# A change to a kernel

A Trainium2 kernel in raw Bass. Each change is traced through the code before it is run; then its result is given, and at the end why.

## The inputs

From the reference program:

~~~python
D_MODEL = 1024
BATCH = 1
SEQ = 256
DEPTH = 1
D_FF = 2816
HEAD_DIM = 64
NSA_HEADS = 8
NSA_KV_GROUPS = 2
NSA_HPG = NSA_HEADS // NSA_KV_GROUPS
CMP_BLOCK = 32
CMP_STRIDE = 16
CMP_HIDDEN = 256
SEL_BLOCK = 64
SEL_TOP_N = 16
SEL_Q_BLOCK = 64
WINDOW = 512
WIN_Q_BLOCK = 128
FOX_HEADS = 8
FOX_Q_BLOCK = 128
MEM_LEN = 256
MEM_HEADS = 4
MEM_HEAD_DIM = D_MODEL // MEM_HEADS
NUM_BUCKETS = 32
MAX_DISTANCE = 128
RMS_EPS = 1e-6
NEG_INF = -1e30
FORCE_BONUS = 1e4
NSA_Q = NSA_HEADS * HEAD_DIM
NSA_KV = NSA_KV_GROUPS * HEAD_DIM
FOX_W = FOX_HEADS * HEAD_DIM
IN_SPLITS = (NSA_Q, NSA_KV, NSA_KV, NSA_KV, NSA_KV, NSA_KV, NSA_KV, 3 * NSA_HEADS,
             FOX_W, FOX_W, FOX_W, FOX_HEADS, D_MODEL, D_MODEL)
IN_WIDTH = NSA_Q + 6 * NSA_KV + 3 * NSA_HEADS + 3 * FOX_W + FOX_HEADS + 2 * D_MODEL
DEPTH_2 = 2
N_A_LAYERS = DEPTH_2 // 2
N_B_LAYERS = DEPTH_2 - N_A_LAYERS
RWKV_HEADS = D_MODEL // HEAD_DIM
GN_EPS = 64e-5
N_Q_HEADS = D_MODEL // HEAD_DIM
N_KV_HEADS = 2
def setup_inputs(seed=0):
    out = dict(first_inputs(seed))
    for name, value in second_inputs(seed + 1).items():
        if name != "x":
            out[name + "_2"] = value
    return out
def setup_inputs(seed=0):
    import zlib
    import numpy as np
    out = dict(_drawn_inputs(seed))
    spreads = {}
    factors = {'ffn1_norm': 4.266,
     'mix_norm': 4.044,
     'cmp_pos_k': 4.257,
     'mem_q_norm': 8.0,
     'mem_kv_norm': 8.0,
     'ffn2_norm': 5.422,
     'ln_mix_2': 2.677,
     'a_w1_2': 8.0,
     'a_w2_2': 8.0,
     'a_gn_g_2': 5.337,
     'a_gn_b_2': 4.672,
     'kv_norm_2': 8.0,
     'k_gain_2': 8.0,
     'b_q_gain_2': 8.0,
     'b_sinks_2': 45.44}
    for name, (base, spread) in spreads.items():
        noise = np.random.default_rng([zlib.crc32(name.encode()), seed]).standard_normal(out[name].shape)
        drawn = base * np.exp(spread * noise) if base else spread * noise
        out[name] = __import__('jax').numpy.asarray(drawn.astype(out[name].dtype))
    for name, factor in factors.items():
        out[name] = (out[name] * factor).astype(out[name].dtype)
    return out
~~~

## The kernel

This version passes the check below. Parts that the changes do not touch are left out, as marked.

~~~python
from contextlib import ExitStack
import numpy as np
import concourse.bass as bass
from concourse import mybir
P = 128
SEQ = 256
TT = SEQ // P
D = 1024
KC = D // P
HD = 64
D_FF = 2816
D_FF2 = 4 * D
HEADS = 8
GROUPS = 2
HPG = HEADS // GROUPS
CMP_STRIDE, CMP_BLOCK = 16, 32
NCMP = SEQ // CMP_STRIDE - 1
# ... lines 18 to 35 left out
ACT = mybir.ActivationFunctionType
AX = mybir.AxisListType.X
SECTIONS = [
    ("ffn1", 3 * D_FF // 256), ("mix", 11), ("cmp", 4), ("gates", 8), ("up", 4), ("mixout", 4),
    ("memk", 4), ("memv", 4), ("memq", 4), ("memo", 4), ("ffn2", 3 * D_FF // 256),
    ("r", 4), ("k", 4), ("v", 4), ("lora", 2), ("wo", 4), ("mlp1", 32), ("kv", 1), ("wq", 4),
    ("wo2", 4), ("mlp2", 32),
]
FIRST = {}
_at = 0
for _name, _n in SECTIONS:
# ... lines 47 to 53 stand in the diff
    ("ln_mix0", 8), ("ln_mix1", 8), ("ln_mlp0", 8), ("ln_mlp1", 8), ("kv_norm", 8), ("mu", 48),
    ("w0", 8), ("a0", 8), ("k_k", 8), ("k_a", 8), ("r_k", 8), ("b_forget", 1), ("k_gain", 1),
    ("q_gain", 1), ("pos_k", 16), ("pos_v", 16), ("cmp_k_w2", 128), ("cmp_v_w2", 128),
    ("misc_w", 256), ("g1_tail", 256),
]
CONST = [
    ("ident", 128), ("causal", 256), ("dist", 256), ("head_sum", 128), ("head_back", 1024),
    ("cmp_valid", 2), ("gram_mask", 64), ("minus_head", 1024),
]
ROWS = [("final_norm", D), ("gn_g", D), ("gn_b", D), ("sinks", 16)]
def offsets(table):
    out, at = {}, 0
# ... lines 66 to 75 left out
    def one(self, n=1):
        self.total += n
        return self.handle, n
    def at(self, k):
        assert self.base + k > 0
        return self.handle, self.base + k
# ... lines 82 to 93 left out
def build(nc, a, out, stop=None):
    ctx = ExitStack()
    with ctx:
# ... lines 97 to 103 left out
        def sb(stack, name, shape, dtype=F32):
            return stack.enter_context(nc.sbuf_tensor(name, shape, dtype))
        def pair(stack, name, shape):
            return tuple(sb(stack, f"{name}_{part}{nc.next_id()}", shape, F32R) for part in ("hi", "lo"))
# ... lines 108 to 110 left out
        e.sig, e.sb, e.stage, e.pair = sig, sb, stage, pair
# ... lines 112 to 115 left out
        e.const = sb(ctx, "const_sb", [P, CONST_N])
        e.small = sb(ctx, "small_sb", [P, SMALL_N])
        e.stat = sb(ctx, "stat", [P, 8])
        e.ps = ctx.enter_context(nc.psum_tensor("ps", [P, 8, 512], F32))
        e.loaded = [Signal(ctx.enter_context(nc.semaphore(f"tile_loaded{i}"))) for i in range(RING)]
        e.tile_hi = Signal(ctx.enter_context(nc.semaphore("tile_hi_ready")))
        e.tile_lo = Signal(ctx.enter_context(nc.semaphore("tile_lo_ready")))
        e.tile_done = Signal(ctx.enter_context(nc.semaphore("tile_done")))
        e.f_dram = nc.dram_tensor("f_dram", [8, 512], F32, kind="Internal").ap()
# ... lines 125 to 152 left out
def const(e, name):
    lo, hi = CONST_AT[name]
    return e.const[:, lo:hi]
def place_in_cut(g):
    return g - sum(r < g for r in RAW)
def feed(e, sp, upto):
    last = min(TILES, upto + RING)
    while e.issued < last:
        g = e.issued
        former = g - RING
        if former in RAW:
            multiplied(e, sp, former)
        elif former >= 0:
            sp.wait_ge(e.tile_lo.handle, 2 * place_in_cut(former) + 2)
        sp.dma_start(e.ring[:, g % RING, :], e.a.stream[g]).then_inc(e.loaded[g % RING].handle, 16)
        e.issued += 1
def multiplied(e, eng, g, half=1):
    eng.wait_ge(e.tile_done.handle, 2 * g + half + 1)
# ... lines 171 to 173 left out
    tile, before = CUT[n // 2], n - SPLIT
# ... lines 175 to 178 left out
def rests_before(e, dve, g):
    rests_after(e, dve, 2 * g - 1)
def heads_after(e, act, done):
    while may_split(e.hi_issued, done):
        n = e.hi_issued
        tile, before = CUT[n // 2], n - SPLIT
# ... lines 185 to 188 left out
        act.activation(e.w_hi[:, n % SPLIT, :], e.ring[:, tile % RING, span(n % 2, HALF)],
                       ACT.Copy).then_inc(e.tile_hi.handle, 1)
        e.hi_issued += 1
def rests_after(e, dve, done):
    while may_split(e.lo_issued, done):
        n = e.lo_issued
        dve.wait_ge(e.tile_hi.handle, n + 1)
        dve.tensor_tensor(e.w_lo[:, n % SPLIT, :], e.ring[:, CUT[n // 2] % RING, span(n % 2, HALF)],
                          e.w_hi[:, n % SPLIT, :].bitcast(F32), ALU.subtract).then_inc(e.tile_lo.handle, 1)
        e.lo_issued += 1
def split_before(e, eng, g):
    (heads_before if eng is e.nc.scalar else rests_before)(e, eng, g)
def tile_after(e, eng, g):
    split_before(e, eng, g + 1)
    multiplied(e, eng, g)
def arrived(e, pe, g, half):
    n = 2 * place_in_cut(g) + half
    pe.wait_ge(e.tile_lo.handle, n + 1)
    return e.w_hi[:, n % SPLIT, :], e.w_lo[:, n % SPLIT, :]
def chunks_of(pair):
    return tuple(part.rearrange("p (k n) -> p k n", k=KC) for part in pair)
def arrived_raw(e, pe, g):
    pe.wait_ge(e.loaded[g % RING].handle, 16 * (g // RING + 1))
    return e.ring[:, g % RING, :]
# ... lines 213 to 215 left out
def product(pe, out, left, right, start, stop):
    pe.matmul(out, left[0], right[0], start=start, stop=False)
    pe.matmul(out, left[0], right[1], start=False, stop=False)
    return pe.matmul(out, left[1], right[0], start=False, stop=stop)
def cut(pair, *index):
    return tuple(part[index] for part in pair)
ALL = slice(None)
def span(n, width):
    return slice(n * width, (n + 1) * width)
def col_to_T(e, pe, g, src, bank):
    for m in range(2):
        w = chunks_of(arrived(e, pe, g, m))
        for k in range(KC):
            mm = product(pe, e.ps[:, bank, span(m, SEQ)], cut(w, ALL, k, ALL), cut(src, ALL, k, ALL),
                         k == 0, k == KC - 1)
        mm.then_inc(*e.tile_done.one())
def col_to_natural(e, pe, g, src, bank):
# ... lines 233 to 239 left out
    mm.then_inc(*e.tile_done.one(2))
def row_to_natural(e, pe, g, src, k0, bank0, first, last):
    for k in range(2):
# ... lines 243 to 247 left out
        mm.then_inc(*e.tile_done.one())
def add_residual(e, dve, bank0, scale):
    for t in range(TT):
        for half in range(2):
# ... lines 252 to 257 left out
def split_scaled(e, act, dve, factor, dst, tmp, whole=None):
    turned, scaled, headed = e.sig("x_turned"), e.sig("x_scaled"), e.sig("x_hi_ready")
    def place(n):
        t, half = n // 2, n % 2
        return ALL, slice(4 * half, 4 * half + 4), span(t, P)
    if act is not None:
        for n in range(4):
            act.wait_ge(*scaled.at(n + 1))
            act.activation(dst[0][place(n)], tmp[:, n], ACT.Copy).then_inc(*headed.one())
# ... lines 267 to 275 left out
def norm_stage(e, gain, src=None, dst=None, plain=False):
    e.stage()
    nc = e.nc
    src = e.x if src is None else src
# ... lines 280 to 283 left out
    with nc.Block() as block, ExitStack() as stack:
# ... lines 285 to 287 left out
        def _(act):
            for t in range(TT):
                act.activation(xn[:, t, :], src[:, t, :], ACT.Square,
                               accum_out=e.stat[:, t:t + 1]).then_inc(*squares.one())
            act.wait_ge(*mean.at(1))
            act.activation(e.stat[:, 4:6], e.stat[:, 2:4], ACT.Sqrt).then_inc(*root.one())
            heads_after(e, act, e.tile_done.total)
            if not plain:
                split_scaled(e, act, None, factor, dst, tmp)
# ... lines 297 to 317 left out
        def _(pe):
            for n in range(4):
                t, half = n // 2, n % 2
                if half == 0:
                    pe.wait_ge(*normed.at(t + 1))
                for k in range(4):
                    tr = pe.transpose(e.ps[:, n, span(k, P)], xn[:, t, span(4 * half + k, P)], const(e, "ident"))
                tr.then_inc(*turned.one())
def ffn_stage(e, section, gain, width, gated):
    with ExitStack() as stack:
        hT = e.pair(stack, "hT", [P, KC, SEQ])
        norm_stage(e, gain, None, hT)
        ffn_products(e, section, hT, width, gated)
def ffn_products(e, section, hT, width, gated):
# ... lines 332 to 335 left out
    g0 = FIRST[section]
# ... lines 337 to 343 left out
    with nc.Block() as block, ExitStack() as stack:
        hid = e.pair(stack, "hidden", [P, depth * 2, SEQ])
        whole = e.sb(stack, f"hidden_whole{nc.next_id()}", [P, 2, 2 * SEQ])
# ... lines 347 to 351 left out
        def _(sp):
            feed(e, sp, g0 + per * steps)
# ... lines 354 to 368 left out
        def _(act):
            for j in range(steps):
# ... lines 371 to 377 left out
                act.activation(slot(hid[0], j), whole[:, j % 2, :], ACT.Copy).then_inc(*hi_ready.one())
# ... lines 379 to 383 left out
        def _(dve):
            for j in range(steps):
# ... lines 386 to 395 left out
                dve.tensor_tensor(slot(hid[1], j), whole[:, j % 2, :], slot(hid[0], j).bitcast(F32),
                                  ALU.subtract).then_inc(*hidden_ready.one())
# ... lines 398 to 402 left out
def project_stage(e, jobs, extra=None):
# ... lines 404 to 410 left out
    def evacuate_all(eng, kind):
        for n, (g, _, _, who, evacuate) in enumerate(jobs):
            split_before(e, eng, g + 1)
            if who == kind:
                multiplied(e, eng, g)
                evacuate(eng, e.ps[:, n % 8, :]).then_inc(*by[kind].one())
    with nc.Block() as block:
        @block.sync
        def _(sp):
            feed(e, sp, jobs[-1][0] + 1)
        @block.tensor
        def _(pe):
            for n, (g, product, src, _, _) in enumerate(jobs):
                if n >= 8:
                    pe.wait_ge(*by[jobs[n - 8][3]].at(order[n - 8]))
                product(e, pe, g, src, n % 8)
        @block.scalar
        def _(act):
            evacuate_all(act, "scalar")
        @block.vector
        def _(dve):
            evacuate_all(dve, "vector")
def out_stage(e, section, src):
    e.stage()
    g0 = FIRST[section]
    with e.nc.Block() as block:
        @block.sync
        def _(sp):
            feed(e, sp, g0 + 4)
        @block.tensor
        def _(pe):
            for i in range(4):
                row_to_natural(e, pe, g0 + i, src, 2 * i, 0, i == 0, i == 3)
        @block.scalar
        def _(act):
            for i in range(4):
                heads_before(e, act, g0 + i + 1)
        @block.vector
        def _(dve):
            for i in range(4):
                tile_after(e, dve, g0 + i)
            add_residual(e, dve, 0, 1.0)
def load_stage(e):
    e.stage()
    nc = e.nc
    loaded, shared, stored, back, table_done, cmp_done, copied, flipped = (
        e.sig(x) for x in ("load0", "shared_loaded", "load1", "load2", "bias_row_ready", "cmp_bias_ready", "bias_row_copied",
                           "bias_flipped"))
    with nc.Block() as block, ExitStack() as stack:
        buckets = e.sb(stack, "bucket_sb", [BUCKETS + 1, 1024])
        table = e.sb(stack, "table_sb", [BUCKETS + 1, HEADS])
        flip = e.sb(stack, "flip_sb", [P, P])
        row = e.sb(stack, "bias_row", [HEADS, 512])
        backwards = e.sb(stack, "bias_backwards", [P, HEADS, SEQ])
        @block.sync
        def _(sp):
            a = e.a
            sp.dma_start(buckets[:, :], e.a.buckets).then_inc(*loaded.one(16))
            sp.dma_start(table[:, :], e.a.table).then_inc(*loaded.one(16))
            sp.dma_start(flip[:, :], e.a.flip).then_inc(*loaded.one(16))
            sp.dma_start(e.x[:, :, :], a.x.rearrange("(t p) d -> p t d", p=P)).then_inc(*shared.one(16))
# ... lines 472 to 482 stand in the diff
            pe.matmul(e.ps[0:HEADS, 0, :], table[:, :], buckets[:, 512:1024], start=True,
                      stop=True).then_inc(*table_done.one())
            for t in range(TT):
                for c in range(NCMP):
                    at = t * P - CMP_STRIDE * c - (CMP_BLOCK - 1) + 255
                    n = (t * NCMP + c) * HEADS
                    mm = pe.matmul(e.ps[:, 1, n:n + HEADS], buckets[:, at:at + P], table[:, :], start=True, stop=True)
            mm.then_inc(*cmp_done.one())
            pe.wait_ge(*back.at(16))
            for b in range(4):
                pe.matmul(e.ps[:, 4 + b, :], flip[:, :], backwards[:, 2 * b:2 * b + 2, :].rearrange("p h n -> p (h n)"),
                          start=True, stop=True).then_inc(*flipped.one())
        @block.vector
        def _(dve):
            dve.wait_ge(*table_done.at(1))
            dve.tensor_copy(row[:, :], e.ps[0:HEADS, 0, :]).then_inc(*copied.one())
            dve.wait_ge(*cmp_done.at(1))
            for t in range(TT):
                n = NCMP * HEADS
                dve.tensor_copy(e.cmp_bias[:, t], e.ps[:, 1, t * n:(t + 1) * n].rearrange("p (c h) -> p h c", h=HEADS))
            for b in range(4):
                dve.wait_ge(*flipped.at(b + 1))
                dve.tensor_copy(e.bias[:, 2 * b:2 * b + 2, :].rearrange("p h n -> p (h n)"), e.ps[:, 4 + b, :])
def store_stage(e):
    e.stage()
    stored = e.sig("stored")
    with e.nc.Block() as block:
        @block.sync
        def _(sp):
            sp.dma_start(e.out.rearrange("(t p) d -> p t d", p=P), e.x[:, :, :]).then_inc(*stored.one(16))
            sp.wait_ge(*stored.at(16))
def final_norm_stage(e):
# ... lines 515 to 518 left out
    with nc.Block() as block, ExitStack() as stack:
        row = e.sb(stack, "final_row", [P, D])
        scratch = e.sb(stack, "final_squares", [P, TT, D])
        @block.sync
        def _(sp):
            sp.dma_start(row[:, :], e.a.rows[:, slice(*ROWS_AT["final_norm"])]).then_inc(*row_loaded.one(16))
        @block.scalar
        def _(act):
            for t in range(TT):
                act.activation(scratch[:, t, :], e.x[:, t, :], ACT.Square,
                               accum_out=e.stat[:, t:t + 1]).then_inc(*squares.one())
            act.wait_ge(*mean.at(1))
            act.activation(e.stat[:, 4:6], e.stat[:, 2:4], ACT.Sqrt).then_inc(*root.one())
# ... lines 532 to 546 left out
def attention_stage(e, units, fillers=(), hT=None, wide=False):
# ... lines 548 to 556 left out
    with nc.Block() as block, ExitStack() as stack:
# ... lines 558 to 567 left out
            def _(sp):
                feed(e, sp, last_tile + 1)
        @block.tensor
        def _(pe):
            for step in range(n + 3):
                if step < n:
# ... lines 574 to 576 left out
                    units[step].scores(pe, [e.ps[:, b + i, :].rearrange("p (l n) -> p l n", l=2)
                                            for i in range(2)]).then_inc(*scores_ready.one())
                if step < len(fillers):
                    if step >= 1:
                        pe.wait_ge(*filled.at(step))
                    col_to_T(e, pe, fillers[step][0], hT, 7)
                u = step - 2
                if 0 <= u < n:
                    blocks = units[u].keys // P
                    pe.wait_ge(*weights_ready.at(u + 1))
                    if u >= 1:
                        pe.wait_ge(*copied.at(u))
                    for lane in range(4):
                        for kb in range(blocks):
                            at = (lane * blocks + kb) * P
                            tr = pe.transpose(e.ps[:, 4 + at // 512, at % 512:at % 512 + P],
                                              s[:, u % DEPTH, lane, kb * P:(kb + 1) * P], const(e, "ident"))
                    tr.then_inc(*turned.one())
                u = step - 3
                if 0 <= u < n:
                    pe.wait_ge(*copied.at(u + 1))
                    if u >= 1:
                        pe.wait_ge(*stored.at(u))
# ... lines 600 to 605 left out
        def _(act):
            for step in range(n + 2):
# ... lines 608 to 616 left out
                if step < len(fillers):
                    g, dst = fillers[step]
                    tile_after(e, act, g)
                    act.activation(dst, e.ps[:, 7, :], ACT.Copy).then_inc(*filled.one())
                u = step - 2
                if u >= 0:
# ... lines 623 to 626 left out
                    src = e.ps[:, 4:6, :].rearrange("p b n -> p (b n)")[:, 0:width]
                    act.activation(pT[:, u % 2, 0:width], src, ACT.Copy).then_inc(*copied.one())
        @block.vector
        def _(dve):
            link = Chain(dve, dve_chain)
            for step in range(n + 3):
                if step < n:
                    dve.wait_ge(*scores_ready.at(step + 1))
# ... lines 635 to 655 left out
                if 0 <= u < n:
# ... lines 657 to 670 left out
                    x.then_inc(*weights_ready.one())
                u = step - 3
                if 0 <= u < n:
                    dve.wait_ge(*values_ready.at(2 * (u + 1)))
                    units[u].store(link, out_ap(u)).then_inc(*stored.one())
def mixer_section(e, stop):
    nc = e.nc
    with ExitStack() as stack:
        m = Parts()
        m.hT = e.pair(stack, "hT", [P, KC, SEQ])
        norm_stage(e, "mix_norm", None, m.hT)
        m.pairs_kv = [e.sb(stack, f"cmp_in{n}", [P, GROUPS, SEQ]) for n in range(2)]
# ... lines 683 to 688 left out
        m.gate = e.sb(stack, "gate_nsa", [P, TT, 3, HEADS])
        m.forget = e.sb(stack, "forget", [P, 6, SEQ])
        m.o_nsa = e.pair(stack, "o_nsa", [P, 4, SEQ])
        m.o_fox = e.pair(stack, "o_fox", [P, 4, SEQ])
        m.ab = e.sb(stack, "gates_ab", [P, 2 * KC, SEQ])
        m.pcT = e.sb(stack, "cmp_weightsT", [NCMP, HEADS, SEQ])
        m.vc = e.sb(stack, "cmp_v", [NCMP, GROUPS, HD])
        mixer_projections(e, m)
        misc_stage(e, m)
        if stop == "mixer.proj":
            return
        compress_stage(e, m)
        if stop == "mixer.cmp":
            return
# ... lines 703 to 709 stand in the diff
        out_stage(e, "mixout", m.hT)
def mixer_projections(e, m):
    g = FIRST["mix"]
    flat = lambda v: v.rearrange("p m n -> p (m n)")
    def to_pairs(act, bank):
        for kind in range(2):
            for group in range(GROUPS):
                src = bank[group * HD:(group + 1) * HD, kind * SEQ:(kind + 1) * SEQ]
                act.activation(m.pairs_kv[kind][0:HD, group, :], src, ACT.Copy)
                last = act.activation(m.pairs_kv[kind][HD:P, group, 0:SEQ - 1], src[:, 1:SEQ], ACT.Copy)
        return last
    def copy_to(dst, scale=1.0):
        return lambda act, bank: act.activation(dst, bank, ACT.Copy, scale=scale)
# ... lines 723 to 725 left out
    project_stage(e, [
        (g, col_to_T, m.hT, "scalar", to_pairs),
        (g + 1, col_to_T, m.hT, "scalar", copy_to(flat(m.q[:, 0:2, :]), s)),
        (g + 2, col_to_T, m.hT, "scalar", copy_to(flat(m.q[:, 2:4, :]), s)),
        (g + 3, col_to_T, m.hT, "scalar", copy_to(flat(m.ksw[:, :, :]))),
        (g + 4, col_to_natural, m.hT, "vector", natural_to(m.vsw[:, :, :])),
        (g + 5, col_to_T, m.hT, "scalar", copy_to(flat(m.qf[:, 0:2, :]), s)),
        (g + 6, col_to_T, m.hT, "scalar", copy_to(flat(m.qf[:, 2:4, :]), s)),
        (g + 7, col_to_T, m.hT, "scalar", copy_to(flat(m.kf[:, 0:2, :]))),
        (g + 8, col_to_T, m.hT, "scalar", copy_to(flat(m.kf[:, 2:4, :]))),
        (g + 9, col_to_natural, m.hT, "vector", natural_to(m.vf[:, :, 0:256])),
        (g + 10, col_to_natural, m.hT, "vector", natural_to(m.vf[:, :, 256:512])),
    ])
def misc_stage(e, m):
    e.stage()
    nc = e.nc
    gates_done, natural_ready, logits_done, z_ready, exp_done, ln_ready, ln_done, chain, act_chain = (
# ... lines 743 to 746 left out
    with nc.Block() as block, ExitStack() as stack:
        natural = e.sb(stack, "forget_natural", [P, TT, HEADS])
        @block.tensor
        def _(pe):
            for t in range(TT):
                for k in range(KC):
                    for part in range(2):
                        mm = pe.matmul(e.ps[:, 1, span(t, 32)], m.hT[part][:, k, span(t, P)].bitcast(F32), w[:, k, :],
# ... lines 755 to 757 left out
            for t in range(TT):
                tr = pe.transpose(e.ps[0:HEADS, 0, span(t, P)], natural[:, t, :], const(e, "ident"))
            tr.then_inc(*logits_done.one())
        @block.vector
        def _(dve):
# ... lines 763 to 766 left out
            dve.tensor_copy(natural[:, :, :], both[:, :, 24:32])
            dve.tensor_copy(m.gate[:, :, :, :].rearrange("p t c h -> p t (c h)"), both[:, :, 0:24]).then_inc(*natural_ready.one())
            dve.wait_ge(*logits_done.at(1))
            dve.tensor_scalar(z, e.ps[0:HEADS, 0, 0:SEQ], small(e, "b_forget")[0:HEADS, :], None,
                              ALU.add).then_inc(*z_ready.one())
            dve.wait_ge(*exp_done.at(1))
            dve.tensor_scalar(work, work, 1.0, None, ALU.add).then_inc(*ln_ready.one())
            dve.wait_ge(*ln_done.at(1))
            link.done(dve.scalar_tensor_tensor(out=ls, in0=z, scalar=0.0, in1=ln, op0=ALU.min, op1=ALU.subtract))
            dve.tensor_tensor_scan(cum, ones, ls, 0.0, ALU.mult, ALU.add)
        @block.scalar
        def _(act):
            link = Chain(act, act_chain)
            act.wait_ge(*natural_ready.at(1))
            gate = m.gate[:, :, :, :].rearrange("p t c h -> p (t c h)")
            act.activation(gate, gate, ACT.Sigmoid)
            act.wait_ge(*z_ready.at(1))
            link.done(act.activation(work, z, ACT.Abs))
# ... lines 785 to 827 stand in the diff
                                   w2v[:, mt, :], start=(mt == 0), stop=(mt == 1))
            mm.then_inc(*vc_done.one())
            pe.wait_ge(*kc_copied.at(1))
            for t in range(TT):
                for i in range(HPG):
                    for g in range(GROUPS):
                        at = (t * HPG + i) * NCMP
                        mm = pe.matmul(e.ps[:, 6 + g, at:at + NCMP], m.q[g * HD:(g + 1) * HD, i, t * P:(t + 1) * P],
                                       kcT[g * HD:(g + 1) * HD, :], start=True, stop=True)
            mm.then_inc(*scores_done.one())
            pe.wait_ge(*weights_ready.at(1))
            for t in range(TT):
                for h in range(HEADS):
                    tr = pe.transpose(e.ps[0:NCMP, h // 2, (h % 2) * SEQ + t * P:(h % 2) * SEQ + (t + 1) * P],
                                      pc[:, t, h, :], const(e, "ident"))
            tr.then_inc(*turned.one())
# ... lines 844 to 860 stand in the diff
            for kind in range(2):
                pos = small(e, "pos_k" if kind == 0 else "pos_v")
# ... lines 863 to 877 stand in the diff
            dve.wait_ge(*vc_done.at(1))
            dve.tensor_copy(m.vc[:, :, :].rearrange("p g d -> p (g d)"), e.ps[0:NCMP, 5, 0:P])
            dve.wait_ge(*scores_done.at(1))
            n = HPG * NCMP
            for g in range(GROUPS):
                for t in range(TT):
                    x = dve.tensor_tensor(pc[:, t, g * HPG:(g + 1) * HPG, :].rearrange("p h c -> p (h c)"),
                                          e.ps[:, 6 + g, t * n:(t + 1) * n],
                                          e.cmp_bias[:, t, g * HPG:(g + 1) * HPG, :].rearrange("p h c -> p (h c)"), ALU.add)
            link.done(x)
            rows = pc[:, :, :, :].rearrange("p t h c -> p (t h) c")
            over = lambda v: v.unsqueeze(2).to_broadcast([P, TT * HEADS, NCMP])
            link.done(dve.tensor_reduce(st[:, 0, :], rows, AX, ALU.max))
            dve.tensor_tensor(rows, rows, over(st[:, 0, :]), ALU.subtract).then_inc(*sub_ready.one())
            dve.wait_ge(*exp_done.at(1))
            link.done(dve.tensor_reduce(st[:, 1, :], rows, AX, ALU.add))
            link.done(dve.reciprocal(st[:, 2, :], st[:, 1, :]))
            for t in range(TT):
                x = dve.scalar_tensor_tensor(out=st[:, 3, t * HEADS:(t + 1) * HEADS], in0=m.gate[:, t, 0, :],
                                             scalar=const(e, "cmp_valid")[:, t:t + 1],
                                             in1=st[:, 2, t * HEADS:(t + 1) * HEADS], op0=ALU.mult, op1=ALU.mult)
            link.done(x)
            dve.tensor_tensor(rows, rows, over(st[:, 3, :]), ALU.mult).then_inc(*weights_ready.one())
# ... lines 901 to 907 stand in the diff
        for kind in range(2):
            for g in range(GROUPS):
                mm = pe.matmul(banks[g][:, kind, 0:keys], m.q[g * HD:(g + 1) * HD, i, t * P:(t + 1) * P],
                               m.ksw[g * HD:(g + 1) * HD, kind, 0:keys], start=True, stop=True)
        return mm
    def combine(dve, banks, s):
        for g in range(GROUPS):
            x = dve.tensor_tensor(s[:, 2 * g:2 * g + 2], banks[g],
                                  e.bias[:, g * HPG + i, cols].unsqueeze(1).to_broadcast([P, 2, keys]), ALU.add)
        return x
    def values(pe, pT, out):
        lasts = []
        for g in range(GROUPS):
            dst = out[g * HD:(g + 1) * HD, 0:P]
            for kind in range(2):
                for kb in range(t + 1):
                    at = kind * P + g * HD
                    pe.matmul(dst, m.vsw[:, kb, at:at + HD], pT[:, 2 * g + kind, kb, :],
                              start=(kind == 0 and kb == 0), stop=False)
            lasts.append(pe.matmul(dst, m.vc[:, g, :], m.pcT[:, g * HPG + i, t * P:(t + 1) * P],
                                   start=False, stop=True))
        return lasts
    def store(link, out):
        return store_pair(link, cut(m.o_nsa, ALL, i, span(t, P)), out[:, 0:P])
    gate = m.gate[:, t, 1:3, :].rearrange("p k (g i) -> p g k i", g=GROUPS)[:, :, :, i]
    return Unit(keys=keys, scores=scores, combine=combine, values=values, store=store, sink=None, gate=gate)
def fox_unit(e, m, t, j):
    keys, cols = keys_of(t)
    minus = const(e, "minus_head").rearrange("p (h n) -> p h n", h=HEADS)
    def scores(pe, banks):
        for cc in range(2):
            for par in range(2):
                pair = 2 * j + cc
                dst = banks[par][:, cc, 0:keys]
                pe.matmul(dst, m.qf[par * HD:(par + 1) * HD, pair, t * P:(t + 1) * P],
                          m.kf[par * HD:(par + 1) * HD, pair, 0:keys], start=True, stop=False)
# ... lines 944 to 965 left out
def up_stage(e, m):
    e.stage()
    nc = e.nc
    g0 = FIRST["up"]
    sig_done, y_done, headed, chain = (e.sig(x) for x in ("sigmoid_done", "y_done", "x_hi_ready", "dve_step"))
    flat = lambda v: v.rearrange("p m n -> p (m n)")
    with nc.Block() as block, ExitStack() as stack:
# ... lines 973 to 975 left out
        def _(sp):
            feed(e, sp, g0 + 4)
        @block.scalar
        def _(act):
            heads_before(e, act, g0 + 1)
            for n in range(4):
                for half in range(2):
                    v = flat(m.ab[:, 8 * half + 2 * n:8 * half + 2 * n + 2, :])
                    act.activation(v, v, ACT.Sigmoid).then_inc(*sig_done.one())
            for n in range(4):
                heads_before(e, act, g0 + n + 1)
                act.wait_ge(*y_done.at(n + 1))
                act.activation(flat(m.hT[0][:, 2 * n:2 * n + 2, :]), y[:, n % 2, :], ACT.Copy).then_inc(*headed.one())
        @block.tensor
        def _(pe):
            for n in range(4):
                if n >= 2:
                    pe.wait_ge(*y_done.at(n - 1))
                for mt in range(2):
# ... lines 995 to 999 left out
                    mm.then_inc(*e.tile_done.one())
# ... lines 1001 to 1017 left out
def memory_section(e, stop):
    nc = e.nc
    with ExitStack() as stack:
# ... lines 1021 to 1023 left out
        om, memT, hT = (e.pair(stack, name, [P, KC, SEQ]) for name in ("o_mem", "memT", "hT"))
# ... lines 1025 to 1030 left out
        def natural(n):
# ... lines 1032 to 1042 left out
        def _(sp):
            sp.dma_start(mem[:, :, :], e.a.mem.rearrange("(t p) d -> p t d", p=P)).then_inc(*loaded.one(16))
            sp.wait_ge(*loaded.at(16))
# ... lines 1046 to 1083 left out
        w.before, w.bT, w.kmT = big(stack, "before", "bT", "kmT")
# ... lines 1085 to 1101 left out
def rwkv_projections(e, w):
# ... lines 1103 to 1112 left out
    with nc.Block() as block:
        @block.sync
        def _(sp):
            sp.dma_start(w.g2_tail[:, :], e.a.g2_tail).then_inc(*tail_loaded.one(16))
            feed(e, sp, g_lora + 2)
        @block.vector
        def _(dve):
# ... lines 1120 to 1125 left out
            def rest(n):
                dve.wait_ge(*headed.at(n + 1))
                dve.tensor_tensor(w.mixed[n % 2][1][:, :, :], xs[n][:, :, :],
                                  w.mixed[n % 2][0][:, :, :].bitcast(F32), ALU.subtract).then_inc(*split.one())
# ... lines 1130 to 1146 left out
        def _(pe):
# ... lines 1148 to 1171 left out
            mm.then_inc(*e.tile_done.one(2))
# ... lines 1173 to 1189 left out
            mm.then_inc(*e.tile_done.one(2))
        @block.scalar
        def _(act):
            def head(n):
# ... lines 1194 to 1196 left out
                act.activation(w.mixed[n % 2][0][:, :, :], xs[n][:, :, :], ACT.Copy).then_inc(*headed.one())
# ... lines 1198 to 1213 left out
            act.activation(w.hid[64:P, 0, :], e.ps[64:P, 5, 0:SEQ], ACT.Copy).then_inc(*lora_hidden.one())
# ... lines 1215 to 1229 left out
def rwkv_prepare(e, w):
# ... lines 1231 to 1238 left out
    before, cum, ep, em = w.before, w.cum, w.ep, w.em
# ... lines 1240 to 1246 left out
    with nc.Block() as block, ExitStack() as stack:
        inv = e.sb(stack, "kk_inverse", [RH, 2, SEQ])
        @block.vector
        def _(dve):
# ... lines 1251 to 1267 left out
            dve.tensor_tensor(all2(before), all2(cum), all2(w.ldT), ALU.subtract).then_inc(*prev_ready.one())
# ... lines 1269 to 1284 left out
        def _(act):
            act.wait_ge(*kk_ready.at(1))
            act.activation(sq, w.bT[:, :, :], ACT.Square).then_inc(*squared.one())
            act.wait_ge(*sums_done.at(1))
            act.activation(inv[:, 0, :], e.ps[0:RH, 0, 0:SEQ], ACT.Sqrt).then_inc(*root.one())
            act.wait_ge(*cum_ready.at(1))
            act.activation(all2(ep), all2(cum), ACT.Exp).then_inc(*exps.one())
            act.activation(all2(em), all2(cum), ACT.Exp, scale=-1.0).then_inc(*exps.one())
            act.wait_ge(*prev_ready.at(1))
            act.activation(all2(before), all2(before), ACT.Exp).then_inc(*exps.one())
# ... lines 1295 to 1326 left out
def rwkv_grams(e, w):
# ... lines 1328 to 1330 left out
    k_done, b_done, turned, copied = (e.sig(x) for x in ("gram_k_done", "gram_b_done", "bk_turned", "bk_copied"))
    read = e.sig("gram_read")
    stored = e.sig("load1")
    mask = const(e, "gram_mask").unsqueeze(1).to_broadcast([P, PAIRS, 2 * C])
    with nc.Block() as block:
        @block.tensor
        def _(pe):
# ... lines 1338 to 1348 left out
            for n in range(8):
                src = (w.bT, w.kmT)[n // 4]
# ... lines 1351 to 1353 left out
                for k in range(4):
                    tr = pe.transpose(e.ps[:, bank, k * P:(k + 1) * P], src[:, 4 * half + k, t * P:(t + 1) * P], const(e, "ident"))
                tr.then_inc(*turned.one())
        @block.vector
        def _(dve):
            for dst, bank0, done in ((v.gram_b, 4, b_done), (v.gram_k, 0, k_done)):
                dve.wait_ge(*done.at(8))
                for b in range(TT):
                    for par in range(2):
                        dve.tensor_tensor(dst[:, b, par * PAIRS:(par + 1) * PAIRS, :],
                                          e.ps[:, bank0 + 2 * b + par, :].rearrange("p (h n) -> p h n", n=2 * C),
                                          mask, ALU.mult).then_inc(*read.one())
        @block.scalar
        def _(act):
            for n in range(8):
                dst = (v.b_nat, v.k_nat)[n // 4]
                t, half = (n % 4) // 2, n % 2
                act.wait_ge(*turned.at(n + 1))
                act.activation(dst[:, t, half * 512:(half + 1) * 512], e.ps[:, 4 + n if n < 4 else n - 4, :], ACT.Copy)
        @block.sync
        def _(sp):
            sp.wait_ge(*read.at(4))
            for ch in range(NCH):
                q, b = ch % 4, ch // 4
                sp.dma_start(e.n_dram[ch].rearrange("h j i -> j h i"),
                             v.gram_b[q * C:(q + 1) * C, b, :, 0:C]).then_inc(*stored.one(16))
            sp.wait_ge(*stored.at(16 * NCH))
def rwkv_inverse(e, w):
    e.stage()
    v = rwkv_views(w)
    loaded, solved, stored, back, chain = (e.sig(x) for x in ("load0", "inverse_ready", "load1", "load2", "dve_step"))
    with e.nc.Block() as block:
        @block.sync
        def _(sp):
            sp.dma_start(v.n.rearrange("p j i -> p (j i)"), e.n_dram.rearrange("c h j i -> (c h) (j i)")).then_inc(*loaded.one(16))
            sp.wait_ge(*solved.at(1))
            sp.dma_start(e.t_dram.rearrange("c h j i -> (c h) (j i)"), v.inv.rearrange("p j i -> p (j i)")).then_inc(*stored.one(16))
            sp.wait_ge(*stored.at(16))
            for ch in range(NCH):
                q, b = ch % 4, ch // 4
                sp.dma_start(v.invT[q * C:(q + 1) * C, b, :, :],
                             e.t_dram[ch].rearrange("h j i -> j h i")).then_inc(*back.one(16))
            sp.wait_ge(*back.at(16 * NCH))
# ... lines 1397 to 1414 left out
    both = lambda name: (e.sig(name + "_even"), e.sig(name + "_odd"))
    z_ready, z_done, chain, loaded = (e.sig(x) for x in ("state_ready", "state_done", "dve_step", "load0"))
    w_done, w_copied, u_done, u_copied, y_done, y_copied = (
        both(x) for x in ("rhs_done", "rhs_copied", "u_done", "u_copied", "y_done", "y_copied"))
# ... lines 1419 to 1439 left out
        def _(sp):
            lo, hi = ROWS_AT["gn_g"][0], ROWS_AT["gn_b"][1]
            sp.dma_start(w.before[:, :, :].rearrange("p m n -> p (m n)"), e.a.rows[:, lo:hi]).then_inc(*loaded.one(16))
            sp.wait_ge(*loaded.at(16))
# ... lines 1444 to 1484 left out
        def _(act):
            copy = lambda dst, src: act.activation(dst, src, ACT.Copy)
            for ch in range(NCH):
                copy_out(act, copy, 0, ch)
                if ch % 4 == 3:
                    copy_y(act, copy, 0, ch)
# ... lines 1491 to 1507 left out
def rwkv_group_norm(e, w, dst):
# ... lines 1509 to 1517 left out
    with e.nc.Block() as block, ExitStack() as stack:
# ... lines 1519 to 1523 left out
        def _(dve):
# ... lines 1525 to 1528 left out
            dve.tensor_tensor(y, y, over(1), ALU.subtract).then_inc(*centred.one())
# ... lines 1530 to 1542 left out
        def _(act):
            act.wait_ge(*centred.at(1))
            act.activation(flat(w.aT), flat(w.bT), ACT.Square).then_inc(*squared.one())
            act.wait_ge(*var_ready.at(1))
            act.activation(st[:, 3, :], st[:, 2, :], ACT.Sqrt).then_inc(*root.one())
            split_scaled(e, act, None, gate, dst, tmp)
        @block.tensor
        def _(pe):
            pe.wait_ge(*y_ready.at(1))
            for n in range(4):
                t, half = n // 2, n % 2
                for k in range(4):
                    tr = pe.transpose(e.ps[:, n, k * P:(k + 1) * P],
                                      tokens(w.bT)[:, t, (4 * half + k) * P:(4 * half + k + 1) * P], const(e, "ident"))
                tr.then_inc(*turned.one())
# ... lines 1558 to 1566 left out
        s.o, kvT, hT = (e.pair(stack, name, [P, KC, SEQ]) for name in ("o_swa", "kvT", "hT"))
# ... lines 1568 to 1572 left out
def swa_projections(e, s, kvT, hT):
# ... lines 1574 to 1581 left out
    with e.nc.Block() as block, ExitStack() as stack:
# ... lines 1583 to 1585 left out
        def _(sp):
            sp.dma_start(s.sinks[:, :], e.a.rows[:, slice(*ROWS_AT["sinks"])]).then_inc(*sinks_loaded.one(16))
            feed(e, sp, g_q + 4)
            sp.wait_ge(*sinks_loaded.at(16))
        @block.tensor
        def _(pe):
# ... lines 1592 to 1594 left out
            mm.then_inc(*e.tile_done.one())
# ... lines 1596 to 1600 left out
            mm.then_inc(*e.tile_done.one())
# ... lines 1602 to 1605 left out
            for pair in range(PAIRS):
                if pair % 2 == 0:
                    pe.wait_ge(*squared.at(pair // 2 + 2))
# ... lines 1609 to 1619 left out
        def _(act):
            tile_after(e, act, g_kv)
            act.activation(s.q[:, PAIRS, :], e.ps[:, 0, 0:SEQ], ACT.Copy).then_inc(*raw.one())
            act.activation(sq[:, PAIRS, :], e.ps[:, 0, 0:SEQ], ACT.Square).then_inc(*squared.one())
            act.activation(s.v[:, :, :], e.ps[:, 5, 0:SEQ].rearrange("p (t n) -> p t n", t=TT), ACT.Copy).then_inc(*raw.one())
            for n in range(4):
                tile_after(e, act, g_q + n)
                act.activation(flat(s.q[:, 2 * n:2 * n + 2, :]), e.ps[:, 1 + n, :], ACT.Copy).then_inc(*raw.one())
# ... lines 1628 to 1679 left out
    for at in range(0, len(columns), 256):
        yield w[:, columns[at:at + 256]].reshape(KC, P, 2, P).transpose(1, 2, 0, 3).reshape(P, TILE)
def row_tiles(w):
    for at in range(0, w.shape[0], 256):
# ... lines 1684 to 1691 left out
    half = n_heads // 2
# ... lines 1693 to 1706 left out
    at, start = {}, 0
# ... lines 1708 to 1710 left out
        at[name] = np.arange(start, start + width)
# ... lines 1712 to 1715 left out
        for half in range(2):
# ... lines 1717 to 1763 left out
    for pair in range(PAIRS):
        for half in range(2):
# ... lines 1766 to 1778 left out
def bucket_rows():
# ... lines 1780 to 1785 left out
    back = np.zeros_like(hot)
    back[:, :511] = hot[:, 510::-1]
    back[BUCKETS, 511] = 1
# ... lines 1789 to 1807 left out
    a.x, a.mem, a.stream, a.small, a.const = (aps[n] for n in ("x", "mem", "stream", "small", "const"))
# ... lines 1809 to 1813 left out
~~~

## The check

Each version is built for the chip and then run in the instruction-level simulator with its race detector on. The run must end, and the outputs must be finite and agree with the reference within bounds. A version can fail by a data race, a semaphore race, a deadlock, NaN or inf, wrong values, a read of memory that it has not written, or a refusal by the build. The simulator fills memory that was never written with NaN and refuses most reads of bytes that still belong to an earlier tile.

## Change 1, to the kernel above

~~~diff
--- before.py
+++ after.py
@@ -47,7 +47,7 @@
     FIRST[_name] = _at
     _at += _n
 TILES = _at
-RAW = [FIRST[name] + n for name, count in (("lora", 2),) for n in range(count)]
+RAW = [FIRST[name] + n for name, count in (("cmp", 4), ("lora", 2)) for n in range(count)]
 CUT = [g for g in range(TILES) if g not in RAW]
 SMALL = [
     ("ffn1_norm", 8), ("mix_norm", 8), ("mem_q_norm", 8), ("mem_kv_norm", 8), ("ffn2_norm", 8),
@@ -472,11 +472,13 @@
             sp.dma_start(e.const[:, :], a.const).then_inc(*shared.one(16))
             sp.dma_start(e.small[:, :], a.small).then_inc(*shared.one(16))
             feed(e, sp, 0)
-            sp.wait_ge(*copied.at(1))
-            sp.dma_start(e.f_dram, row[:, :]).then_inc(*stored.one(16))
-            sp.wait_ge(*stored.at(16))
-            sp.dma_start(backwards[:, :, :], bass.AP(e.f_dram.tensor, 0, [[1, P], [512, HEADS], [1, SEQ]])).then_inc(*back.one(16))
             sp.wait_ge(*shared.at(48))
+        @block.scalar
+        def _(act):
+            act.wait_ge(*copied.at(1))
+            act.dma_start(e.f_dram, row[:, :]).then_inc(*stored.one(16))
+            act.wait_ge(*stored.at(16))
+            act.dma_start(backwards[:, :, :], bass.AP(e.f_dram.tensor, 0, [[1, P], [512, HEADS], [1, SEQ]])).then_inc(*back.one(16))
         @block.tensor
         def _(pe):
             pe.wait_ge(*loaded.at(48))
@@ -703,7 +705,7 @@
         attention_stage(e, [nsa_unit(e, m, t, i) for t in range(TT) for i in range(HPG)]
                         + [fox_unit(e, m, t, j) for t in range(TT) for j in range(2)],
                         fillers=[(FIRST["gates"] + n, m.ab[:, 2 * n:2 * n + 2, :].rearrange("p m n -> p (m n)"))
-                                 for n in range(8)], hT=m.hT)
+                                 for n in range(FILLERS, 8)], hT=m.hT)
         if stop == "mixer.att":
             return
         up_stage(e, m)
@@ -785,43 +787,52 @@
             act.activation(work, work, ACT.Exp, scale=-1.0).then_inc(*exp_done.one())
             act.wait_ge(*ln_ready.at(1))
             act.activation(ln, work, ACT.Ln).then_inc(*ln_done.one())
+FILLERS = 2
 def compress_stage(e, m):
     e.stage()
     nc = e.nc
     g0 = FIRST["cmp"]
     NB = GROUPS * NCMP
-    (blocks_whole, blocks_hi, blocks_ready, gelu_done, kc_done, vc_done, kc_copied, scores_done, sub_ready, exp_done, weights_ready,
+    (filled, hidden_turned, hidden_copied, blocks_ready, gelu_done, kc_done, vc_done, kc_copied, scores_done, sub_ready, exp_done, weights_ready,
      turned, chain) = (e.sig(x) for x in (
-         "blocks_whole_ready", "blocks_hi_ready", "blocks_ready", "cmp_gelu_done", "cmp_k_ready", "cmp_v_ready", "cmp_k_copied", "scores_ready",
+         "filler_copied", "cmp_hidden_turned", "cmp_hidden_copied", "blocks_ready", "cmp_gelu_done", "cmp_k_ready", "cmp_v_ready", "cmp_k_copied", "scores_ready",
          "max_ready", "sums_ready", "weights_ready", "weights_turned", "dve_step"))
     with nc.Block() as block, ExitStack() as stack:
-        whole = [e.sb(stack, f"cmp_blocks{n}", [P, 16, GROUPS * NCMP]) for n in range(2)]
-        blocks = [e.pair(stack, f"cmp_blocks{n}", [P, 16, GROUPS * NCMP]) for n in range(2)]
+        blocks = [e.sb(stack, f"cmp_blocks{n}", [P, 16, GROUPS * NCMP]) for n in range(2)]
+        natural = e.sb(stack, "cmp_hidden_natural", [NB, 2, 256])
         hidden = [e.sb(stack, f"cmp_hidden{n}", [P, 2, NB]) for n in range(2)]
         kcT = e.sb(stack, "cmp_kT", [P, NCMP])
         pc = e.sb(stack, "cmp_scores", [P, TT, HEADS, NCMP])
         st = e.sb(stack, "cmp_stats", [P, 4, TT * HEADS])
         @block.sync
         def _(sp):
-            feed(e, sp, g0 + 4)
+            feed(e, sp, g0 + 4 + FILLERS)
         @block.tensor
         def _(pe):
             for kind in range(2):
                 pe.wait_ge(*blocks_ready.at(kind + 1))
                 for half in range(2):
-                    for mt in range(2):
-                        w = chunks_of(arrived(e, pe, g0 + 2 * kind + half, mt))
-                        for k in range(KC):
-                            mm = product(pe, e.ps[:, 2 * kind + mt, 0:NB], cut(w, ALL, k, ALL),
-                                         cut(blocks[kind], ALL, 8 * half + k, ALL),
-                                         half == 0 and k == 0, half == 1 and k == KC - 1)
-                        mm.then_inc(*e.tile_done.one())
-            pe.wait_ge(*gelu_done.at(1))
+                    w = arrived_raw(e, pe, g0 + 2 * kind + half).rearrange("p (m k n) -> p m k n", m=2, k=KC)
+                    for k in range(KC):
+                        mm = pe.matmul(e.ps[0:NB, kind, 0:256].rearrange("p (m n) -> p m n", m=2),
+                                       blocks[kind][:, 8 * half + k, :], w[:, :, k, :],
+                                       start=(half == 0 and k == 0), stop=(half == 1 and k == KC - 1))
+                    mm.then_inc(*e.tile_done.one(2))
+            for n in range(FILLERS):
+                if n >= 1:
+                    pe.wait_ge(*filled.at(n))
+                col_to_T(e, pe, g0 + 4 + n, m.hT, 7)
+            for kind in range(2):
+                pe.wait_ge(*gelu_done.at(kind + 1))
+                for mt in range(2):
+                    tr = pe.transpose(e.ps[:, 2, (2 * kind + mt) * 32:(2 * kind + mt) * 32 + NB],
+                                      natural[:, kind, span(mt, P)], const(e, "ident")[0:NB, 0:NB])
+            tr.then_inc(*hidden_turned.one())
+            pe.wait_ge(*hidden_copied.at(1))
             w2k, w2v = (small(e, f"cmp_{x}_w2").rearrange("p (k n) -> p k n", k=2) for x in "kv")
             for mt in range(2):
                 mm = pe.matmul(e.ps[0:HD, 4, 0:NB], w2k[:, mt, :], hidden[0][:, mt, :], start=(mt == 0), stop=(mt == 1))
             mm.then_inc(*kc_done.one())
-            pe.wait_ge(*gelu_done.at(2))
             for g in range(GROUPS):
                 for mt in range(2):
                     mm = pe.matmul(e.ps[0:NCMP, 5, g * HD:(g + 1) * HD], hidden[1][:, mt, g * NCMP:(g + 1) * NCMP],
@@ -844,17 +855,16 @@
         @block.scalar
         def _(act):
             for kind in range(2):
-                act.wait_ge(*blocks_whole.at(kind + 1))
-                act.activation(blocks[kind][0][:, :, :], whole[kind][:, :, :], ACT.Copy).then_inc(*blocks_hi.one())
-            for kind in range(2):
-                split_before(e, act, g0 + 2 * kind + 1)
                 tile_after(e, act, g0 + 2 * kind + 1)
-                act.activation(hidden[kind][:, :, :], e.ps[:, 2 * kind:2 * kind + 2, 0:NB],
-                               ACT.Gelu_apprx_tanh).then_inc(*gelu_done.one())
+                act.activation(natural[:, kind, :], e.ps[0:NB, kind, 0:256], ACT.Gelu_apprx_tanh).then_inc(*gelu_done.one())
+            for n in range(FILLERS):
+                tile_after(e, act, g0 + 4 + n)
+                act.activation(m.ab[:, 2 * n:2 * n + 2, :].rearrange("p m n -> p (m n)"), e.ps[:, 7, :],
+                               ACT.Copy).then_inc(*filled.one())
             act.wait_ge(*sub_ready.at(1))
             act.activation(pc[:, :, :, :].rearrange("p t h c -> p (t h c)"),
                            pc[:, :, :, :].rearrange("p t h c -> p (t h c)"), ACT.Exp).then_inc(*exp_done.one())
-            heads_after(e, act, 2 * (g0 + 4))
+            heads_after(e, act, 2 * (g0 + 4 + FILLERS))
         @block.vector
         def _(dve):
             link = Chain(dve, chain)
@@ -863,15 +873,16 @@
                 for half in range(2):
                     src = m.pairs_kv[kind][:, :, 16 * half:16 * half + 240].rearrange("p g (c s) -> p s g c", s=16)[:, 0:16:2]
                     x = dve.tensor_tensor(
-                        whole[kind][:, 8 * half:8 * half + 8, :].rearrange("p s (g c) -> p s g c", g=GROUPS), src,
+                        blocks[kind][:, 8 * half:8 * half + 8, :].rearrange("p s (g c) -> p s g c", g=GROUPS), src,
                         pos[:, 8 * half:8 * half + 8].unsqueeze(2).unsqueeze(3).to_broadcast([P, 8, GROUPS, NCMP]), ALU.add)
-                x.then_inc(*blocks_whole.one())
+                x.then_inc(*blocks_ready.one())
+            for n in range(FILLERS):
+                rests_before(e, dve, g0 + 5 + n)
+            dve.wait_ge(*hidden_turned.at(1))
             for kind in range(2):
-                dve.wait_ge(*blocks_hi.at(kind + 1))
-                dve.tensor_tensor(blocks[kind][1][:, :, :], whole[kind][:, :, :], blocks[kind][0][:, :, :].bitcast(F32),
-                                  ALU.subtract).then_inc(*blocks_ready.one())
-            for n in range(4):
-                rests_before(e, dve, g0 + n + 1)
+                x = dve.tensor_copy(hidden[kind][:, :, :], e.ps[:, 2, 64 * kind:64 * kind + 64].rearrange(
+                    "p (m n) -> p m n", m=2)[:, :, 0:NB])
+            x.then_inc(*hidden_copied.one())
             dve.wait_ge(*kc_done.at(1))
             dve.tensor_copy(kcT[0:HD, :], e.ps[0:HD, 4, 0:NCMP])
             dve.tensor_copy(kcT[HD:P, :], e.ps[0:HD, 4, NCMP:NB]).then_inc(*kc_copied.one())
@@ -901,7 +912,7 @@
             dve.wait_ge(*turned.at(1))
             dve.tensor_copy(m.pcT[:, :, :].rearrange("p h n -> p (h n)"),
                             e.ps[0:NCMP, 0:4, :].rearrange("p b n -> p (b n)"))
-            rests_after(e, dve, 2 * (g0 + 4))
+            rests_after(e, dve, 2 * (g0 + 4 + FILLERS))
 def nsa_unit(e, m, t, i):
     keys, cols = keys_of(t)
     def scores(pe, banks):
~~~

### Trace

1. The diff, hunk by hunk.
 - `RAW` gains the four "cmp" tiles, which changes `CUT` and `place_in_cut`.
 - `load_stage`: the `f_dram` store and the `backwards` load move from sync to a scalar block; semaphores `copied`, `stored`, `back`.
 - `mixer_section`: attention fillers become `range(FILLERS, 8)`.
 - `compress_stage`, set-up and PE: `FILLERS = 2`; new signals `filled`, `hidden_turned`, `hidden_copied`; `blocks` are single F32 tensors; new `natural` [30, 2, 256]; sync feeds to `g0 + 4 + FILLERS`. PE multiplies raw tiles into banks 0 and 1, runs two `col_to_T` fillers into bank 7, and transposes into bank 2.
 - `compress_stage`, scalar: Gelu into `natural`, two bank 7 copies into `m.ab`, larger `heads_after`.
 - `compress_stage`, vector: writes `blocks` directly, `rests_before(g0 + 5 + n)`, and copies bank 2 to `hidden`.
 - The last `rests_after` bound grows by two tiles.

2. Tile numbers. `3 * D_FF // 256` = 33, so mix is 33..43, cmp 44..47, gates 48..55. `RAW` holds 44..47 plus the two lora tiles. `place_in_cut(48)` = 44, so its halves are n = 88 and 89, and `CUT[44]` = 48. `arrived`, `feed` and the splitters all go through that numbering. `tile_done` still counts all tiles: each raw tile does `.one(2)`, so tile 44 ends at 90 and tile 47 at 96, which is what `multiplied` (2g+2) expects. `feed` for a former tile in `RAW` waits on `multiplied`, which guards the slot the raw matmul reads. These counts agree.

3. `load_stage`. Scalar waits `copied.at(1)`, stores `row`, waits `stored.at(16)`, then loads `backwards`. PE still waits `back.at(16)` before its flip matmuls. The Trainium skill's DMA page asks for the full semaphore count before a dependent DMA is issued, and the wait on `stored` gives that. Scalar may issue HWDGE DMAs. Sync keeps `shared.at(48)`. The DRAM round trip remains ordered.

4. Raw product. Is the layout right? `w` is `p (m k n)` with m=2, k=8, n=128. The tile builder transposes to (P, 2, KC, P), the same order. Stationary `blocks[kind][:, 8*half+k, :]` is [128, 30]; moving `w[:, :, k, :]` is [128, 2, 128]; output is 30 partitions by 256 columns in bank `kind`. Start is set at half 0, k 0 and stop at half 1, k 7, with each group in its own bank. 256 fp32 columns fit a bank. The result is natural [30, 256], as Gelu reads it.

5. Transposes. `natural[:, kind, span(mt, P)]` is [30, 128], the identity is [30, 30], and the output is [128, 30] at columns 0, 32, 64, 96 of bank 2. Vector reads 64*kind..64*kind+64 as (2, 32) and takes 0:30, so the unwritten two columns of each block are never read. PE waits `gelu_done.at(1)`, then `at(2)`. `hidden_copied` precedes the w2 matmuls and sits on the second of two vector copies; the Trainium skill gives VectorE's queue as strict FIFO. Shapes and producers match.

6. Could the start deadlock? PE's raw products need only `blocks_ready` from vector and `loaded` from sync. Vector raises `blocks_ready` twice before any `rests_before`. Sync's recycling of raw slots depends on PE alone. Scalar's Gelu for kind 0 follows tile 45, which PE completes without scalar. For tiles 48 and 49 PE needs splits: scalar calls `split_before(g0 + 5)` and `(g0 + 6)` inside `tile_after`, and vector calls `rests_before` with the same two arguments. The bodies of `heads_before` and `may_split` are left out, so their exact bounds cannot be set down; no cycle shows in the printed lines.

7. Bank 7. Two users now share it inside this stage.
 - Filler 0 (tile 48): PE writes 512 columns of bank 7; scalar waits `tile_done` 98, copies `e.ps[:, 7, :]`, `filled` = 1.
 - Filler 1 (tile 49): PE waits `filled.at(1)`, writes bank 7; scalar waits `tile_done` 100, copies bank 7, `filled` = 2.
 - Scores: `e.ps[:, 6 + g, at:at + NCMP]`, with g = 1, is bank 7 again, columns 0..119, written by PE after `kc_copied`.
 PE's only `filled` wait is inside `if n >= 1`, with n = 1. No `filled.at(2)` appears. The question is whether another chain makes the second copy finish before the g = 1 score matmuls.

8. The waits PE passes after filler 1 are `gelu_done.at(1)` and `at(2)`, `hidden_copied.at(1)` and `kc_copied.at(1)`. The Gelus stand before both filler copies in scalar's program, so they say nothing of copy 2. `hidden_copied` and `kc_copied` come from vector, which before them waits on `hidden_turned` and `kc_done`, both from PE, and on `tile_hi` inside `rests_before`.

9. Could a `tile_hi` wait carry copy 2? Scalar's heads for tile 49's step are issued by `split_before(g0 + 6)` at the front of `tile_after`, before `multiplied` and before the copy. The next heads are in `heads_after(e, act, 2 * (g0 + 4 + FILLERS))`, behind `act.wait_ge(*sub_ready.at(1))`. Vector raises `sub_ready` only after `scores_done`. If vector needed one of those later heads before `kc_copied`, the stage would hang, since scores need `kc_copied`. So whatever the unseen bounds are, `tile_hi` either does not order copy 2 or closes a deadlock. Matching arguments on both engines point to the former.

10. The failure. After filler 1, scalar reads all of bank 7 while PE may continue through transposes, the w2 matmuls and bank 6 scores into bank 7 columns 0..119 on partitions 0..127. Nothing orders the ACT read against the PE write. The Trainium skill's PSUM page says TensorE writing a bank and quadrant that ScalarE reads must be guarded by a semaphore, and a collision there is an error. Timing might separate them, because PE makes two trips through vector first, but that is not an ordering.

11. Remaining places. The `turned` transposes overwrite banks 0..3 after `weights_ready`, by which point the Gelu and `hidden` reads are ordered. Attention starts at gates tile 50, after fillers 48 and 49 advanced `tile_done` to 100. `m.ab[:, 0:4]` is written here and 4:16 by the six remaining fillers, so `m.ab` is covered. `FILLERS` is a module global that exists before the functions run.

12. Weighing. Numbering, shapes, raw tile recycling and DRAM order hold. The certain gap, present on every schedule as a missing edge, is bank 7: the second filler's scalar copy against PE's g = 1 scores. Deadlock in the splitting is only a possibility behind unseen lines. The forecast is a data race reported on PSUM bank 7.

Verdict before the run: it fails with a data race (chance of passing: 8 in 100).

### Result

The version failed with a data race.

~~~text
PsumBankConflict: PSUM bank conflict (core 0): PE WRITE(ps) and the earlier Activation READ(ps) both use PSUM bank 7, partitions 0-31, and nothing orders them: the earlier instruction is Activation instruction #156 and engine PE is only synchronized with Activation instructions through #155.
Prior Instruction I-3245 : ACT Activation wait:S[tile_done]>=100 out=[dt.float32@gates_ab_set+512:[[4096, 128], [1, 512]]] in=[dt.float32@ps_set+3584:[[4096, 128], [1, 512]], 0, 1, 0] func=ActivationFunctionType.Copy  update:S[filler_copied]++1
Current Instruction I-3186 :  PE Matmult out=[dt.float32@ps_set+3584:[[4096, 128], [1, 15]]] in=[dt.float32@cmp_kT_set+960:[[15, 64], [1, 15]], dt.float32@q_nsa_set+65536:[[1024, 64], [1, 128]]] start_tensor_calc=True stop_tensor_calc=True tile_size=(64, 128) tile_position=(64, 0) 
~~~

## Trying a fix

Step 10 found this. Activation #156, I-3245, is the copy behind `tile_done` 100; its `filler_copied` increment goes unwaited. PE's I-3186, the g = 1 score matmul, is synchronized only through Activation #155. PE must wait for `filled` at `FILLERS` before those scores reuse bank 7.

~~~diff
--- before.py
+++ after.py
@@ -840,4 +840,5 @@
             mm.then_inc(*vc_done.one())
             pe.wait_ge(*kc_copied.at(1))
+            pe.wait_ge(*filled.at(FILLERS))
             for t in range(TT):
                 for i in range(HPG):
~~~

The new wait puts both scalar copies of bank 7 before every score matmul. It adds no cycle: copy 2 needs only `tile_done` 100, which PE raises earlier, and scalar reaches `sub_ready` only after that copy. The count is exactly two increments. What remains is a later fault hidden by the first, likely in the attention stage, whose split bounds are partly left out. Chance of passing: 88 in 100.

The patched version passed the check.

The run confirms that waiting for both copies closes the conflict and that no fault lay hidden behind it in the simulator; the patched version was not run on a chip. It cures the fault and gives up only the overlap of copy 2 with the first g = 0 score matmul. "copy 2 needs only `tile_done` 100" says more than the printed lines show: scalar must first pass `split_before`, and the body of `heads_before`, with its waits, is left out. That the new wait closes no cycle there rests on the passing run.

## Why change 1 failed

The deciding rule is the one that step 10 cites: accesses by two engines to one bank and quadrant must be ordered by semaphores. Before the change, the printed scalar code of this stage had no bank 7 read, and the fillers ran in attention. An overlap on a chip would raise `PSUM_COLLISION` and could spoil the copied data; whether PE's two trips through vector always outlast the copy was not tested.

The trace in hindsight. The forecast before the run was right, by the real cause. Steps 7 and 8 decided it, and they hold. The count holds too: tile 49 ends at 2·49 + 2 = 100. Score columns also recount: the last `at` is 7·15 = 105, so columns run 0..119.

Step 6 left its doubt open because `may_split` and `heads_before` are left out; the argument of step 9 holds whatever their bounds are. The failing run confirms that nothing carries the copy to PE, and the patched version, which leaves splitting alone, settles the deadlock doubt of step 6 for the simulator.

To carry over. When work that evacuates a PSUM bank is moved into another stage, list every use of that bank there and check that the last evacuation, not only the earlier ones, is ordered, by a direct wait or through other engines' waits, before another engine next accesses the same bank and quadrant.
